# A change to a kernel

A Trainium2 kernel in raw Bass. Each change is traced through the code before it is run; then its result is given, and at the end why.

## The inputs

From the reference program:

~~~python
D_MODEL = 1024
BATCH = 1
SEQ = 1024
DEPTH = 1
N_META = 16
CHUNK = 128
Q_BLOCK = 128
PAD = CHUNK - N_META
D_SSD = 2 * D_MODEL
SSD_HEAD_DIM = 64
H_SSD = D_SSD // SSD_HEAD_DIM
SSD_GROUPS = 4
D_STATE = 128
CONV_K = 4
CONV_DIM = D_SSD + 2 * SSD_GROUPS * D_STATE
H_ATT = 16
ATT_HEAD_DIM = 64
D_ATT = H_ATT * ATT_HEAD_DIM
N_COLS = D_SSD + CONV_DIM + H_SSD + D_ATT + 3 * D_ATT + H_ATT + 2 * D_MODEL
EPS = 1e-6
PLE_DIM = 256
HEAD_DIM = 64
DIFF_HEADS = 4
DIFF_QK = 2 * HEAD_DIM
DIFF_V = 2 * HEAD_DIM
DIFF_WIDTH = DIFF_HEADS * DIFF_V
DIL_HEADS = 8
DIL_WIDTH = DIL_HEADS * HEAD_DIM
DIL_PATTERNS = ((128, 1), (512, 4), (2048, 16))
MIX_WIDTH = DIFF_WIDTH + DIL_WIDTH
NORM_EPS = 1e-6
MASK_VALUE = -1e30
IN_SPLIT_SIZES = (
    DIFF_HEADS * DIFF_QK,
    DIFF_HEADS * DIFF_QK,
    DIFF_WIDTH,
    DIL_WIDTH,
    DIL_WIDTH,
    DIL_WIDTH,
    MIX_WIDTH,
)
IN_WIDTH = sum(IN_SPLIT_SIZES)
_drawn_inputs = setup_inputs
def setup_inputs(seed=0):
    out = dict(first_inputs(seed))
    for name, value in second_inputs(seed + 1).items():
        if name != "x":
            out[name + "_2"] = value
    return out
def setup_inputs(seed=0):
    import zlib
    import numpy as np
    out = dict(_drawn_inputs(seed))
    spreads = {}
    factors = {'mix_norm_g_2': 6.635,
     'diff_q_norm_g_2': 8.0,
     'diff_k_norm_g_2': 8.0,
     'lambda_q1_2': 6.07,
     'lambda_k1_2': 4.399,
     'lambda_k2_2': 3.909,
     'diff_sub_norm_g_2': 8.0,
     'dil_q_norm_g_2': 8.0,
     'dil_k_norm_g_2': 8.0,
     'ple_norm_g_2': 8.0}
    for name, (base, spread) in spreads.items():
        noise = np.random.default_rng([zlib.crc32(name.encode()), seed]).standard_normal(out[name].shape)
        drawn = base * np.exp(spread * noise) if base else spread * noise
        out[name] = __import__('jax').numpy.asarray(drawn.astype(out[name].dtype))
    for name, factor in factors.items():
        out[name] = (out[name] * factor).astype(out[name].dtype)
    return out
~~~

## The kernel

This version passes the check below. Parts that the changes do not touch are left out, as marked.

~~~python
import concourse.bass as bass
from concourse import mybir
from contextlib import ExitStack
import math
F32 = mybir.dt.float32
F32R = mybir.dt.float32r
BF16 = mybir.dt.bfloat16
ALU = mybir.AluOpType
ACT = mybir.ActivationFunctionType
P = 128
D = 1024
T = 1024
META = 16
L = META + T
KT = D // P
CH = T // P
# ... lines 17 to 56 left out
        last = gemm_k(nc, out, w_hi, w_lo, a_hi(k), a_lo(k), k, kk)
# ... lines 58 to 61 left out
class Weights:
    def __init__(self, nc, ctx, src):
        self.nc, self.src, self.base = nc, src, -2
        self.raw = ctx.enter_context(nc.sbuf_tensor("w_raw", [P, 2, KT, P], F32))
        self.hi = ctx.enter_context(nc.sbuf_tensor("w_hi", [P, 2, KT, P], F32R))
        self.lo = ctx.enter_context(nc.sbuf_tensor("w_lo", [P, 2, KT, P], F32R))
# ... lines 68 to 72 left out
        self.ready = s("split")
# ... lines 74 to 77 left out
    def load(self, eng, i, per, n):
        m = i * per + (self.base + n + 2)
        eng.wait_ge(self.raw_free, m + 1)
        src = self.src[bass.ds(m, 1)].rearrange("a p k -> (a p) k")
# ... lines 82 to 96 left out
def norm_phase(nc, K, name, xT, cols, pieces, gain, u_hi, u_lo, keep=None):
    C = cols
    with ExitStack() as ctx:
        sq = ctx.enter_context(nc.sbuf_tensor(name + "_sq", [P, 2, C], F32))
        rs = ctx.enter_context(nc.sbuf_tensor(name + "_rs", [P, C], F32))
        rt = ctx.enter_context(nc.sbuf_tensor(name + "_rt", [P, C], F32))
        un = ctx.enter_context(nc.sbuf_tensor(name + "_un", [P, 2, C], F32))
# ... lines 104 to 108 left out
        ps = K.psum
# ... lines 110 to 119 left out
        def _(act):
# ... lines 121 to 125 left out
            for j, (a, b) in enumerate(pieces):
                nc.scalar.activation(rt[:, a:b], ps[:, 512 * j:512 * j + b - a], ACT.Sqrt, scale=1.0 / D,
                                     bias=K.eps[:, 0:1]).then_inc(rooted, 1)
# ... lines 129 to 156 left out
def load_phase(nc, K, xT):
    with ExitStack() as ctx:
# ... lines 159 to 163 left out
        ms = s("eps_set")
        block = ctx.enter_context(nc.Block())
        ps = K.psum
        halves = ctx.enter_context(nc.sbuf_tensor("halves_f32", [P, 6 * P], F32))
        consts = [(halves, K.d["halves"]), (K.ident, K.d["ident"]), (K.tri, K.d["tri"]), (K.gains, K.d["gains"]), (K.pairs, K.d["pairs"])]
        @block.sync
        def _(sp):
            for dst, src in consts:
                sp.dma_start(dst[:, :], src).then_inc(const_in, 16)
            for c in range(CH + 1):
                n = META if c == 0 else P
                src = K.d["meta"] if c == 0 else K.d["x"][0, P * (c - 1):P * c, :]
# ... lines 176 to 205 left out
        def _(act):
            for c in range(CH + 1):
                a, b = chunk_cols(c)
                for h in range(2):
                    u = 2 * c + h
                    act.wait_ge(turned, u + 1)
                    bank = ps[:, 512 * (u % 4):512 * (u % 4) + 512].rearrange("p (f n) -> p f n", f=4)
                    nc.scalar.activation(xT[:, 4 * h:4 * h + 4, a:b], bank[:, :, 0:b - a], ACT.Copy).then_inc(copied, 1)
def small_phase(nc, K, u_hi, u_lo, sm):
    NCH = CH + 1
    with ExitStack() as ctx:
# ... lines 217 to 233 left out
        w_in, w_split, proj, V, A, G, X, pemm, st, rows = (s("dtf_" + n) for n in
            ["loaded", "wsplit", "projected", "dve", "act", "pool", "x", "pe", "stored", "rows"])
        block = ctx.enter_context(nc.Block())
        ps = K.psum
# ... lines 238 to 300 left out
        def _(dve):
# ... lines 302 to 314 left out
            tt, ts = nc.vector.tensor_tensor, nc.vector.tensor_scalar
# ... lines 316 to 356 left out
def ssd_phase(nc, K, u_hi, u_lo, sm):
    NCH, NP = CH + 1, 6 * 3
    with ExitStack() as ctx:
# ... lines 360 to 382 left out
        h_ok, t_ok, y_ok, y1_ok = s("h"), s("t"), s("y"), s("y1")
# ... lines 384 to 387 left out
        ps = K.psum
        bank = lambda n, w=512: ps[:, 512 * n:512 * n + w]
# ... lines 390 to 496 left out
        def _(act):
# ... lines 498 to 501 left out
            with act.Fori(0, GROUPS) as g:
# ... lines 503 to 537 left out
                for h in range(2):
                    nc.scalar.activation(rms[:, 512 * h:512 * (h + 1)], bank(2 + h), ACT.Sqrt, scale=1.0 / 512,
                                         bias=K.eps[:, 0:1]).then_inc(rooted, 1)
# ... lines 541 to 544 left out
        def _(dve):
# ... lines 546 to 548 left out
            with dve.Fori(0, GROUPS) as g:
                ch = Chain(dve, dchain, 1 + 6 * 3 + 7 + 1, g)
                tt, stt = nc.vector.tensor_tensor, nc.vector.scalar_tensor_tensor
# ... lines 552 to 637 left out
def ssd_out_phase(nc, K):
    NY = 16
    with ExitStack() as ctx:
# ... lines 641 to 647 left out
        hi_ok, lo_ok, done, copied, stored = s("hi"), s("lo"), s("done"), s("copied"), [s("stored0"), s("stored1")]
        block = ctx.enter_context(nc.Block())
        ps = K.psum
# ... lines 651 to 728 left out
def least(eng, sem, n):
    if not isinstance(n, int) or n > 0:
        eng.wait_ge(sem, n)
def fox_phase(nc, K, u_hi, u_lo):
# ... lines 733 to 737 left out
    pieces = [[(0, 0, 144, 0), (1, 0, 272, 144)], [(2, 0, 400, 0), (3, 512, 528, 400)], [(3, 0, 512, 0)],
# ... lines 739 to 763 left out
    with ExitStack() as ctx:
# ... lines 765 to 768 left out
        vT, zT = sb("f_vT", [P, L]), sb("f_zT", [P, T])
        V = sb("f_v", [P, CH + 1, 3, 64])
        ncb = sb("f_decay", [P, 2, L])
        ek, eq = sb("f_keyrows", [P, 2, L], F32R), sb("f_queryrows", [P, T], F32R)
        mn = sb("f_max", [P, CH, P])
        junk = sb("f_junk", [P, 2, 512])
        pt = sb("f_exp", [P, 2, 2, 512])
        num, den = sb("f_num", [P, 512]), sb("f_den", [P, 512])
# ... lines 777 to 782 left out
        z_ok, den_ok, num_ok, y_ok = s("z"), s("den"), s("num"), s("y")
# ... lines 784 to 786 left out
        ps = K.psum
        ST, MX, OB, FB = 0, 1024, 2048, 3072
# ... lines 789 to 794 left out
        def _(sp):
            def lines(g, r):
                for j in range(2):
                    src = nc_src[g, j:j + 1] if isinstance(g, int) else nc_src[bass.ds(g, 1), j]
                    sp.dma_start(ncb[:, j], src.to_broadcast([P, L])).then_inc(nc_in, 16)
                for j in range(2):
                    src = row_src[g, j] if isinstance(g, int) else row_src[bass.ds(g, 1), j].rearrange("g a l -> (g a) l")
# ... lines 802 to 833 left out
        def _(pe):
# ... lines 835 to 853 left out
            def turn_values(p, r, u, more=True):
                g = (G0, G1, G2).index(u)
                free_bank(p, u, more)
                bank = bank_of(place(r, u, more), 512)
# ... lines 858 to 861 left out
            def scores(p, r, x):
                h, kb = units[x]
# ... lines 864 to 915 left out
            def values(p, x, more):
                h, kb = units[x]
# ... lines 918 to 973 left out
        def _(act):
            def empty(p, r, u, more=True):
                n = index(p, u, more)
                bank = lambda w: bank_of(place(r, u, more), w)
# ... lines 978 to 980 left out
                if u in (G0, G1, G2):
# ... lines 982 to 984 left out
                    src = bank(512)[0:rs, 0:P * m].rearrange("p (c t d) -> p c t d", c=m, t=2)
# ... lines 986 to 994 left out
            def exps(p, x):
                h, kb = units[x]
                n, q0 = rows(h, kb), first(h, kb) - 512 * h
                act.wait_ge(st_ok, p * NU + x + 1)
                act.wait_ge(pv_ok, p * NU + x - 1 + NU)
                src = ps[0:n, ST:ST + 1024].rearrange("p (j c) -> p j c", j=2)
                nc.scalar.activation(pt[0:n, x % 2, :, q0:512], src[:, :, q0:512], ACT.Exp, scale=0.125).then_inc(exp_ok, 1)
# ... lines 1002 to 1065 left out
        def _(dve):
# ... lines 1067 to 1088 left out
            def finish(p, h):
                dve.wait_ge(den_ok, p * 2 + h + 1)
                nc.vector.tensor_tensor(num[:, :], num[:, :], den[:, :], ALU.mult).then_inc(num_ok, 1)
                dve.wait_ge(num_ok, p * 2 + h + 1)
                dve.wait_ge(z_ok, p + 1)
                dve.wait_ge(stored[h], p * 16 + 16)
                nc.vector.tensor_tensor(yt[:, h], num[:, :], zT[:, 512 * h:512 * h + 512], ALU.mult).then_inc(y_ok, 1)
# ... lines 1096 to 1122 left out
            dve.sem_inc(y_ok, 2)
# ... lines 1124 to 1126 left out
            nc.vector.memset(mn[:, :, :], 0.0).then_inc(cleared, 1)
# ... lines 1128 to 1140 left out
def merge_phase(nc, K, u_hi, u_lo):
    with ExitStack() as ctx:
# ... lines 1143 to 1148 left out
        bias = sb("m_bias", [P, 2 * KT])
# ... lines 1150 to 1154 left out
        ps = K.psum
# ... lines 1156 to 1162 left out
        def _(sp):
            sp.dma_start(bias[:, :], K.d["gate_bias"]).then_inc(b_in, 16)
# ... lines 1165 to 1194 left out
        def _(act):
# ... lines 1196 to 1199 left out
            for k in range(KT):
                act.wait_ge(y_in[k % 2], 16 * (k // 2 + 1))
                nc.scalar.activation(y_hi[:, k], raw[:, k % 2], ACT.Copy).then_inc(hi_ok, 1)
# ... lines 1203 to 1206 left out
            for f in range(KT):
                for n in range(2):
                    for h in range(2):
# ... lines 1210 to 1214 left out
                        nc.scalar.activation((sa if n else sg)[:, 512 * h:512 * (h + 1)], ps[:, 1024 * n + 512 * h:1024 * n + 512 * (h + 1)],
                                             ACT.Sigmoid, bias=bias[:, KT * n + f:KT * n + f + 1]).then_inc(sig_ok, 1)
# ... lines 1217 to 1247 left out
def linear_phase(nc, K, name, src, dst, add=False):
    with ExitStack() as ctx:
# ... lines 1250 to 1257 left out
        ps = K.psum
        @block.sync
        def _(sp):
            for k in range(2):
                W.load(sp, 0, 8, k)
            for k in range(KT):
                if k >= 4:
                    sp.wait_ge(lo_ok, k - 3)
                sp.dma_start(raw[:, k % 4], src[k]).then_inc(a_in[k % 4], 16)
# ... lines 1267 to 1294 left out
        def _(act):
            for k in range(KT):
                act.wait_ge(a_in[k % 4], 16 * (k // 4 + 1))
                nc.scalar.activation(a_hi[:, k], raw[:, k % 4], ACT.Copy).then_inc(hi_ok, 1)
            for u in range(2 * KT):
# ... lines 1300 to 1304 left out
                nc.scalar.activation(dst[:, u // 2, 512 * (u % 2):512 * (u % 2 + 1)], ps[:, 512 * (u % 8):512 * (u % 8 + 1)],
                                     ACT.Copy).then_inc(copied, 1)
        @block.vector
        def _(dve):
# ... lines 1309 to 1311 left out
            if add:
                dve.wait_ge(back_in, 16)
                for u in range(2 * KT):
                    dve.wait_ge(unit, u + 1)
                    at = dst[:, u // 2, 512 * (u % 2):512 * (u % 2 + 1)]
                    nc.vector.tensor_tensor(at, at, ps[:, 512 * (u % 8):512 * (u % 8 + 1)], ALU.add).then_inc(copied, 1)
def residual_phase(nc, K, o, gain, xr):
    with ExitStack() as ctx:
        sb = lambda n, sh, dt=F32: ctx.enter_context(nc.sbuf_tensor(n, sh, dt))
        sq, rs = sb("r_sq", [P, 2, T]), sb("r_rs", [P, T])
# ... lines 1322 to 1326 left out
        ps = K.psum
# ... lines 1328 to 1331 left out
        def _(act):
            for k in range(KT):
                if k >= 2:
                    act.wait_ge(summed, k - 1)
                nc.scalar.activation(sq[:, k % 2], o[:, k], ACT.Square).then_inc(squared, 1)
            act.wait_ge(summed, KT)
            for h in range(2):
                nc.scalar.activation(rs[:, 512 * h:512 * (h + 1)], ps[:, 512 * h:512 * (h + 1)], ACT.Sqrt, scale=1.0 / D,
                                     bias=K.eps[:, 0:1]).then_inc(rooted, 1)
# ... lines 1341 to 1349 left out
        def _(dve):
# ... lines 1351 to 1356 left out
            for k in range(POOL, KT):
                dve.wait_ge(scaled, k + 1)
                nc.vector.tensor_tensor(xr[:, k], xr[:, k], o[:, k], ALU.add).then_inc(added, 1)
        @block.gpsimd
        def _(pool):
            pool.wait_ge(x_in, 16)
            for k in range(POOL):
                pool.wait_ge(scaled, k + 1)
                nc.gpsimd.tensor_tensor(xr[:, k], xr[:, k], o[:, k], ALU.add).then_inc(added_pool, 1)
def mixers_phase(nc, K, u_hi, u_lo):
    PASSES, DIFF, U, SPAN = 8, 4, 16, 2 * T - P
    diff = lambda p: p < DIFF
    GK0, GK1, GQ0, GQ1, GV0, GV1, GZ0, GZ1 = range(8)
    HK, HQ, HV, HZ = range(4)
    sums_of = {3: GK0, 4: GK1, 5: GQ0, 7: GQ1}
# ... lines 1372 to 1381 stand in the diff
        if x == 1 and p >= 1 and diff(p - 1):
            out.append(("N", p - 1, 1))
        if x == 9 and p >= 0 and diff(p):
            out.append(("N", p, 0))
        if q < PASSES:
            if x in sums_of:
                out.append(("S", q, sums_of[x]))
            if x == 12:
                out.append(("T", q, 0))
            if x == 14:
                out.append(("E", q, 0))
        return out
    number = {}
    for p in range(-1, PASSES):
# ... lines 1396 to 1398 left out
    roots = {it: n for n, it in enumerate(it for it in number if it[0] in "SN")}
    nexts = lambda p, x: 16 * p + x + 1 if 0 <= 16 * p + x + 1 < 16 * PASSES else None
    def pieces(p, x):
        if x < 5 and p >= 0:
            return [(p, 11 + x)]
        return [(p + 1, a) for a in first_pieces.get(x, [])] if p + 1 < PASSES else []
    with ExitStack() as ctx:
# ... lines 1406 to 1411 left out
        vT, zT = sb("vT", [P, 2, 512]), sb("zT", [P, 3, 512])
        pt = sb("exp", [P, 3, 2, 512])
        S = sb("biased", [P, 2, T])
        sq, un = sb("sq", [P, 2, 512]), sb("un", [P, 2, 512])
        mn, eq, ek = sb("maxrows", [P, 2, 4, P]), sb("queryrows", [P, 2, 512], F32R), sb("keyrows", [P, P], F32R)
        num, den = sb("num", [P, 512]), sb("den", [P, 512])
        par = sb("par", [P, 2, 3])
        mx, nm, ls, ln, inv = (sb(n, [P, 2, 8, 2]) for n in ("max", "negmax", "sum", "logsum", "invsum"))
        lse, lseh = sb("lse", [P, 8]), sb("lse_hi", [P, 8], F32R)
        s = lambda n: semaphore(nc, ctx, "a_" + n)
        const_ok, cleared, par_in, strip_in = s("const"), s("cleared"), s("par_in"), [s("strip_in0"), s("strip_in1")]
        gfull, gfree, sfull, sfree = s("proj_full"), s("proj_free"), s("small_full"), s("small_free")
        sq_ok, rs_ok, rs_c, un_ok, hi_ok, lo_ok = s("squared"), s("rs"), s("rs_chain"), s("scaled"), s("hi"), s("lo")
        mx_full, ttr_ok, neg_ok, qexp_ok, ln_ok, lse_c, mn_ok = (s(n) for n in
# ... lines 1426 to 1440 stand in the diff
                eng.wait_ge(sem, n)
        @block.sync
        def _(sp):
            sp.dma_start(par[:, 0], K.d["par_diff"]).then_inc(par_in, 16)
            sp.dma_start(par[:, 1], K.d["par_dil"]).then_inc(par_in, 16)
            def load_strips(q):
                least(sp, add_ok, 16 * (q - 1))
                for j in range(1 if diff(q) else 2):
                    src = K.d["strips"][q if diff(q) else DIFF + 2 * (q - DIFF) + j]
                    sp.dma_start(strips[:, q % 2, j], src).then_inc(strip_in[q % 2], 16)
            def store(p, h):
                n = 2 * p + h
                sp.wait_ge(y_ok, n + 1)
# ... lines 1454 to 1456 left out
            for p in range(-1, PASSES):
# ... lines 1458 to 1460 left out
                if q < PASSES:
# ... lines 1462 to 1464 left out
                if q < PASSES:
# ... lines 1466 to 1468 left out
                    store(p, 0)
                if q + 1 < PASSES:
                    W.load(sp, 0, 0, 4 * q + 4)
            store(PASSES - 1, 1)
            for i in range(3):
# ... lines 1474 to 1484 stand in the diff
                    at = slice(512 * g, 512 * g + 512)
                    hi, lo = k_hi[:, q % 2, at], k_lo[:, q % 2, at]
                    least(pool, st_ok, 16 * (q - 1))
                else:
# ... lines 1489 to 1495 stand in the diff
                nc.gpsimd.tensor_tensor(lo, un[:, c % 2], hi.bitcast(F32), ALU.subtract).then_inc(lo_ok, 1)
# ... lines 1497 to 1505 stand in the diff
                        W.split(pool, 0, 0, 4 * p + 3)
                    if x in (4, 8, 12) and q < PASSES:
                        W.split(pool, 0, 0, 4 * q + x // 4 - 1)
        @block.tensor
        def _(pe):
            def project(q, g, k):
                n = 8 * q + g
                a = 512 * (g % 2)
                if k == 0:
                    least(pe, gfree, n - 1)
                    if g % 2 == 0:
                        W.wait(pe, 0, 0, 4 * q + g // 2)
                w = g // 2 % 2
                last = gemm_k(nc, gbank(n), W.hi[:, w], W.lo[:, w], u_hi[:, k, a:a + 512], u_lo[:, k, a:a + 512], k)
                if k == KT - 1:
                    last.then_inc(gfull, 1)
# ... lines 1522 to 1545 stand in the diff
                pe.wait_ge(lo_ok, 4 * q + (3 if i < 4 else 4))
                least(pe, ttr_ok, 16 * q + a)
                least(pe, sfree, before)
                qs, ks = ((2 * q + i // 4) % 3, slice(P * (i % 4), P * (i % 4) + P)), slice(512 * f, 512 * f + 512)
                terms = [(q_hi, k_hi), (q_hi, k_lo), (q_lo, k_hi)] if diff(q) else [(q_hi, k_hi)]
                for t, (qa, ka) in enumerate(terms):
                    for j in range(2):
                        r = slice(64 * j, 64 * j + 64)
                        last = nc.tensor.matmul(ps[:, MX + 512 * j:MX + 512 * j + 512], qa[r, qs[0], qs[1]], ka[r, q % 2, ks],
                                                start=(t == 0), stop=(t == len(terms) - 1))
                last.then_inc(mx_full, 1)
            def scores(X):
                p, h, kb = X // 16, X % 16 // 8, X % 8
                if X % 16 == 0:
                    pe.wait_ge(lo_ok, 4 * p + 4)
                if X % 8 == 0:
                    pe.wait_ge(sfree, number[("E", p, h)] + 1)
                least(pe, add_ok, X)
                out = lambda j: ps[:, ST + 512 * j:ST + 512 * j + 512]
                ks, qs = slice(P * kb, P * kb + P), (2 * p + h) % 3
                for t, (ka, qa) in enumerate([(k_hi, q_hi), (k_hi, q_lo), (k_lo, q_hi)]):
                    for j in range(2):
                        r = slice(64 * j, 64 * j + 64)
                        nc.tensor.matmul(out(j), ka[r, p % 2, ks], qa[r, qs], start=(t == 0), stop=False)
                for j in range(2):
                    r = slice(64 * j, 64 * j + 64)
                    last = nc.tensor.matmul(out(j), ek[r, :], eq[r, h], start=False, stop=True)
                last.then_inc(st_ok, 1)
            def values(X):
# ... lines 1575 to 1580 stand in the diff
                    pe.wait_ge(w_ok, X + 1)
                    last = nc.tensor.matmul(ps[:, OB + 512 * h:OB + 512 * h + 512], V[:, kb, 2:4].rearrange("p t d -> p (t d)"),
                                            pt[:, X % 3, 0], start=(kb == 0), stop=(kb == 7))
                else:
                    pe.wait_ge(exp_ok, X + 1)
                    for j in range(2):
                        last = nc.tensor.matmul(ps[:, OB + 512 * j:OB + 512 * j + 512], V[:, kb, j:j + 2].rearrange("p t d -> p (t d)"),
                                                pt[:, X % 3, j], start=(kb == 0), stop=(kb == 7))
                last.then_inc(pv_ok, 1)
            pe.wait_ge(const_ok, 2)
            before = done = 0
            for p in range(-1, PASSES):
                q = p + 1
# ... lines 1594 to 1612 stand in the diff
                        values(16 * p + x)
        @block.scalar
        def _(act):
            def empty(q, g):
                n = 8 * q + g
# ... lines 1618 to 1620 left out
                if g <= GQ1:
                    c = 4 * q + g
                    least(act, un_ok, c - 1)
                    nc.scalar.activation(sq[:, g % 2], gbank(n), ACT.Square).then_inc(sq_ok, 1)
                    least(act, lo_ok, c - 1)
                    nc.scalar.activation(un[:, g % 2], gbank(n), ACT.Copy).then_inc(gfree, 1)
                elif g <= GV1:
# ... lines 1628 to 1634 stand in the diff
                    least(act, stored[m % 3], 16 * (m // 3))
                    nc.scalar.activation(zT[:, m % 3], gbank(n), ACT.Copy).then_inc(gfree, 1)
            def serve(it):
# ... lines 1638 to 1664 stand in the diff
            def row_sums(q, i):
                act.wait_ge(neg_ok, 8 * q + i + 1)
                for j in range(2):
                    nc.scalar.activation(S[:, j], S[:, j], ACT.Exp, bias=nm[:, q % 2, i, j:j + 1],
                                         accum_out=ls[:, q % 2, i, j:j + 1]).then_inc(qexp_ok, 1)
            def logs(q, h):
                act.wait_ge(qexp_ok, 16 * q + 8 * h + 8)
                i = slice(4 * h, 4 * h + 4)
                nc.scalar.activation(ln[:, q % 2, i], ls[:, q % 2, i], ACT.Ln).then_inc(ln_ok, 1)
                act.wait_ge(ln_ok, 2 * (2 * q + h) + 1)
                nc.scalar.activation(inv[:, q % 2, i], ln[:, q % 2, i], ACT.Exp, scale=-1.0).then_inc(ln_ok, 1)
            def copy_out(p, h):
# ... lines 1677 to 1680 left out
                if diff(p):
                    o = b if h else a
                    nc.scalar.activation(den[:, :], o, ACT.Square)
                    nc.scalar.activation(num[:, :], o, ACT.Copy).then_inc(o_ok, 1)
                else:
# ... lines 1686 to 1688 left out
                    nc.scalar.activation(num[64:P, :], b[64:P], ACT.Copy).then_inc(o_ok, 1)
# ... lines 1690 to 1697 left out
            for p in range(-1, PASSES):
                q = p + 1
                for x in range(U):
                    X = nexts(p, x)
                    if x == 0 and p >= 1:
# ... lines 1703 to 1716 stand in the diff
                    for n, a in pieces(p, x):
                        if a % 2 == 1 and diff(n):
                            row_sums(n, a // 2)
                    if x == 15 and q < PASSES:
                        gates(q)
            copy_out(PASSES - 1, 1)
        @block.vector
        def _(dve):
            tt, stt = nc.vector.tensor_tensor, nc.vector.scalar_tensor_tensor
            def add(X):
                p, h, kb = X // 16, X % 16 // 8, X % 8
                dve.wait_ge(st_ok, X + 1)
                least(dve, pv_ok, X - 2)
                o = strip_at(kb, 512 * h)
                strip = strips[:, p % 2, 0:1, o:o + 512].to_broadcast([P, 2, 512]) if diff(p) else strips[:, p % 2, :, o:o + 512]
                tt(pt[:, X % 3], ps[:, ST:ST + 1024].rearrange("p (j c) -> p j c", j=2), strip, ALU.add).then_inc(add_ok, 1)
            def scale(q, g):
                c = 4 * q + g
# ... lines 1735 to 1744 stand in the diff
                if a == 0:
                    dve.wait_ge(strip_in[q % 2], strips_by(q))
                if f == 0 and (diff(q) or (q == DIFF and a == 0)):
                    least(dve, qexp_ok, 16 * q + 2 * i)
                if not diff(q) and a % 8 == 0:
                    dve.wait_ge(sfull, number[("E", q - 1, a // 8)] + 1)
                    if q == DIFF:
                        nc.vector.memset(mn[:, a // 8, :, 1:P:64], 0.0)
                if f == 1:
                    dve.wait_ge(ttr_ok, 16 * q + a)
                o = strip_at(i, 512 * f)
                for j in range(2):
                    m = mx[:, q % 2, i, j:j + 1] if diff(q) else mn[:, i // 4, i % 4, 64 * j:64 * j + 1]
                    last = nc.vector.tensor_tensor_reduce(out=S[:, j, 512 * f:512 * f + 512], in0=ps[:, MX + 512 * j:MX + 512 * j + 512],
                                                          in1=strips[:, q % 2, 0 if diff(q) else j, o:o + 512], scale=0.125,
                                                          scalar=m if f else -3e38, op0=ALU.add, op1=ALU.max, accum_out=m)
                last.then_inc(ttr_ok, 1)
                if f == 1 and diff(q):
                    dve.wait_ge(ttr_ok, 16 * q + a + 1)
                    nc.vector.tensor_scalar(nm[:, q % 2, i], mx[:, q % 2, i], -1.0, None, ALU.mult).then_inc(neg_ok, 1)
            def weigh(X):
                dve.wait_ge(exp_ok, X + 1)
                stt(pt[:, X % 3, 0], pt[:, X % 3, 1], K.neglam[:, 0:1], pt[:, X % 3, 0], ALU.mult, ALU.add).then_inc(w_ok, 1)
            strips_by = lambda q: 16 * sum(1 if diff(i) else 2 for i in range(q % 2, q + 1, 2))
            def lse_rows(q, h):
                n = 2 * q + h
                dve.wait_ge(ln_ok, 2 * n + 2)
                i = slice(4 * h, 4 * h + 4)
                tt(inv[:, q % 2, i], inv[:, q % 2, i], ls[:, q % 2, i], ALU.mult).then_inc(lse_c, 1)
                dve.wait_ge(lse_c, 4 * n + 1)
                stt(ln[:, q % 2, i], inv[:, q % 2, i], -1.0, ln[:, q % 2, i], ALU.add, ALU.add).then_inc(lse_c, 1)
                dve.wait_ge(lse_c, 4 * n + 2)
                rows, high = lse[:, :].rearrange("p (i j) -> p i j", j=2), lseh[:, :].rearrange("p (i j) -> p i j", j=2)
                tt(rows, mx[:, q % 2, i], ln[:, q % 2, i], ALU.add).then_inc(lse_c, 1)
                dve.wait_ge(lse_c, 4 * n + 3)
                nc.vector.tensor_copy(high, rows).then_inc(lse_c, 1)
                dve.wait_ge(lse_c, 4 * n + 4)
                if q:
                    dve.wait_ge(sfull, number[("E", q - 1, h)] + 1)
                nc.vector.tensor_copy(mn[:, h, :, 0:P:64], high.bitcast(F32)).then_inc(mn_ok, 1)
                tt(mn[:, h, :, 1:P:64], rows, high.bitcast(F32), ALU.subtract).then_inc(mn_ok, 1)
                dve.wait_ge(mn_ok, 2 * n + 2)
            def invert(p, h, part):
# ... lines 1788 to 1800 stand in the diff
                    dve.wait_ge(inv_ok, 2 * (n - 2 * DIFF) + 2)
                    tt(num[:, :], num[:, :], den[:, :], ALU.mult).then_inc(num_ok, 1)
                dve.wait_ge(num_ok, n + 1)
                dve.wait_ge(z_ok, n + 1)
                tt(zT[:, m], num[:, :], zT[:, m], ALU.mult).then_inc(y_ok, 1)
            nc.vector.memset(halves[:, :], -0.5 * EPS)
            nc.vector.memset(ek[:, :].bitcast(F32), 0.0)
            nc.vector.memset(mn[:, :, :, :], 0.0).then_inc(cleared, 1)
# ... lines 1809 to 1815 left out
            for p in range(-1, PASSES):
                q = p + 1
                for x in range(U):
                    X = nexts(p, x)
                    if X is not None:
                        add(X)
                    if p >= 1 and not diff(p - 1) and x in (1, 2):
# ... lines 1823 to 1831 stand in the diff
                    for n, a in pieces(p, x):
# ... lines 1833 to 1842 stand in the diff
def lambda_phase(nc, K):
    LAM0 = 0.8 - 0.6 * math.exp(0.0)
    with ExitStack() as ctx:
        sb = lambda n, sh: ctx.enter_context(nc.sbuf_tensor("lam_" + n, sh, F32))
        v, pr, e, par = sb("v", [P, 4, 64]), sb("pr", [P, 2, 64]), sb("e", [P, 2]), sb("par", [P, 3])
# ... lines 1848 to 1855 left out
        def _(act):
            act.wait_ge(V, 2)
            nc.scalar.activation(e[:, :], e[:, :], ACT.Exp).then_inc(A, 1)
# ... lines 1859 to 1869 left out
def final_phase(nc, K, u_hi, u_lo, xr):
    with ExitStack() as ctx:
# ... lines 1872 to 1885 left out
        ps = K.psum
        out = K.d["out"][0].rearrange("(c p) (f n) -> f p c n", p=P, n=P)
        def back(act, f):
            for h in range(2):
# ... lines 1890 to 1892 left out
                nc.scalar.activation(ot[:, f % 2, 4 * h:4 * h + 4].rearrange("p c n -> p (c n)"),
                                     ps[:, 2048 + 512 * h:2048 + 512 * (h + 1)], ACT.Copy).then_inc(copied, 1)
# ... lines 1895 to 1954 left out
        def _(act):
            for g in range(2):
                act.wait_ge(pturn, 4 * g + 4)
                for k in range(2):
                    nc.scalar.activation(pT[:, k, 512 * g:512 * (g + 1)], ps[:, 3072 + 512 * k:3072 + 512 * (k + 1)], ACT.Copy).then_inc(p_ok, 1)
            act.wait_ge(p_ok, 4)
            nc.scalar.activation(p_hi[:, :, :], pT[:, :, :], ACT.Copy).then_inc(p_hi_ok, 1)
# ... lines 1962 to 1973 left out
        def _(dve):
            dve.wait_ge(p_hi_ok, 1)
            nc.vector.tensor_tensor(p_lo[:, :, :], pT[:, :, :], p_hi[:, :, :].bitcast(F32), ALU.subtract).then_inc(p_lo_ok, 1)
            for f in range(KT):
# ... lines 1978 to 1981 left out
                nc.vector.tensor_tensor(xr[:, f], xr[:, f], gate[:, :], ALU.add).then_inc(sum_ok, 1)
def program(nc, d, s):
    K = Kernel(d, s)
    with ExitStack() as top:
        sb = lambda n, sh, dt=F32: top.enter_context(nc.sbuf_tensor(n, sh, dt))
        K.psum = top.enter_context(nc.psum_tensor("psum", [P, 4096], F32))
        K.ident, K.tri, K.ones = sb("ident", [P, P]), sb("tri", [P, P]), sb("ones", [P, P])
        K.eps = sb("eps", [P, 1])
        K.pairs = sb("pairs", [P, P])
        K.neglam, K.outgain = sb("neglam", [P, 1]), sb("outgain", [P, 1])
        K.gains = sb("gains", [P, 4 * KT])
        K.W = Weights(nc, top, K.d["w_all"])
# ... lines 1994 to 2054 left out
def kernel(**inputs):
# ... lines 2056 to 2080 left out
    halves = np.stack([np.eye(P, dtype=np.float32), later.T, later]).reshape(3, 2, 64, P).transpose(2, 0, 1, 3).reshape(64, 6 * P)
# ... lines 2082 to 2128 left out
~~~

## The check

Each version is built for the chip and then run in the instruction-level simulator with its race detector on. The run must end, and the outputs must be finite and agree with the reference within bounds. A version can fail by a data race, a semaphore race, a deadlock, NaN or inf, wrong values, a read of memory that it has not written, or a refusal by the build. The simulator fills memory that was never written with NaN and refuses most reads of bytes that still belong to an earlier tile.

## Change 1, to the kernel above

~~~diff
--- before.py
+++ after.py
@@ -1372,10 +1372,10 @@
     normed_at = {4: GK0, 5: GK1, 6: GQ0, 8: GQ1}
     shares = [5, 5, 5, 5, 4, 4, 4, 4, 4, 3, 3, 3, 3, 4, 4, 4]
     share = [[divmod(i, KT) for i in range(sum(shares[:x]), sum(shares[:x + 1]))] for x in range(U)]
-    first_pieces = {8: [0], 9: [1, 2], 10: [3], 11: [4, 5], 12: [6, 7], 13: [8], 14: [9], 15: [10]}
+    first_pieces = {7: [0], 8: [1], 9: [2], 10: [3], 11: [4, 5], 12: [6, 7], 13: [8], 14: [9], 15: [10]}
     def smalls(p, x):
         q, out = p + 1, []
-        if x == 0 and p >= 0:
+        if x == 2 and p >= 0:
             out.append(("T", p, 1))
         if x == 6 and p >= 0:
             out.append(("E", p, 1))
@@ -1426,15 +1426,19 @@
             ["keys_full", "max", "negmax", "sums", "logsum", "lse_chain", "maxrows"])
         st_ok, add_ok, exp_ok, w_ok, pv_ok = (s(n) for n in ["scores", "added", "exp", "w", "values"])
         o_ok, den_ok, den_c, inv_ok, num_ok, y_ok, z_ok = (s(n) for n in ["o_copied", "den", "den_chain", "inverted", "num", "y", "z"])
-        root_c, half_step, step_ok = (s(n) for n in ["root_chain", "half_step", "newton"])
+        root_c, step_ok = s("root_chain"), s("newton")
         stored = [s(f"stored{i}") for i in range(3)]
         block = ctx.enter_context(nc.Block())
         ps = K.psum
         ST, MX, OB, GB = 0, 1024, 2048, 3072
         gbank = lambda n: ps[:, GB + 512 * (n % 2):GB + 512 * (n % 2) + 512]
-        small = ps[:, MX:MX + 512]
-        ms = vT[:, 1]
+        own = lambda p: p < DIFF
+        bank_at = lambda p, x: (OB + 512 * (x < 8)) if own(p) else MX
+        placed = {it: bank_at(p, x) for p in range(-1, PASSES) for x in range(U) for it in smalls(p, x)}
+        small = lambda it: ps[:, placed[it]:placed[it] + 512]
+        ms = lambda it: vT[:, (it[2] if it[0] == "S" else 1 - it[2]) % 2]
         halves = sb("minus_half_eps", [P, 1])
+        y2 = lambda it: sq[:, 1] if it[0] == "N" else vT[:, 0] if it[2] == GQ1 else den[:, :]
         strip_at = lambda i, c: T - P - P * i + c
         def least(eng, sem, n):
             if n > 0:
@@ -1474,11 +1478,6 @@
                 sp.wait_ge(stored[i], 16 * len(range(i, 2 * PASSES, 3)))
         @block.gpsimd
         def _(pool):
-            def newton(it, y, ready, n):
-                pool.wait_ge(ready, n)
-                nc.gpsimd.tensor_tensor(ms, ms, y, ALU.mult).then_inc(half_step, 1)
-                pool.wait_ge(half_step, roots[it] + 1)
-                nc.gpsimd.tensor_tensor(ms, ms, y, ALU.mult).then_inc(step_ok, 1)
             def split_rows(q, g):
                 c = 4 * q + g
                 if g in (GK0, GK1):
@@ -1489,7 +1488,6 @@
                     n = 2 * q + g - GQ0
                     hi, lo = q_hi[:, n % 3], q_lo[:, n % 3]
                     least(pool, st_ok, 16 * (q - 1) + (8 if g == GQ1 else 0))
-                newton(("S", q, g), sq[:, g % 2], rs_ok, c + 1)
                 pool.wait_ge(un_ok, c + 1)
                 nc.gpsimd.tensor_copy(hi, un[:, c % 2]).then_inc(hi_ok, 1)
                 pool.wait_ge(hi_ok, c + 1)
@@ -1497,9 +1495,6 @@
             for p in range(-1, PASSES):
                 q = p + 1
                 for x in range(U):
-                    for kind, n, h in smalls(p, x - 1) if x else []:
-                        if kind == "N":
-                            newton(("N", n, h), den[:, :], den_ok, 2 * n + h + 1)
                     if q < PASSES and x in normed_at:
                         split_rows(q, normed_at[x])
                     if x == 0 and p >= 0:
@@ -1522,24 +1517,26 @@
             def extra(it, done):
                 kind, q, g = it
                 least(pe, sfree, number[it])
-                least(pe, ttr_ok, done)
+                if placed[it] == MX:
+                    least(pe, ttr_ok, done)
+                bank = small(it)
                 if kind == "S":
                     pe.wait_ge(sq_ok, 4 * q + g + 1)
-                    last = nc.tensor.matmul(small, K.pairs[:, :], sq[:, g % 2], start=True, stop=True)
+                    last = nc.tensor.matmul(bank, K.pairs[:, :], sq[:, g % 2], start=True, stop=True)
                 if kind == "N":
                     pe.wait_ge(o_ok, 2 * q + g + 1)
-                    last = nc.tensor.matmul(small, K.ones[:, :], den[:, :], start=True, stop=True)
+                    last = nc.tensor.matmul(bank, K.ones[:, :], den[:, :], start=True, stop=True)
                 if kind == "T":
                     pe.wait_ge(gfree, 8 * q + GV0 + g + 1)
                     for m in range(4):
-                        last = nc.tensor.transpose(small[:, P * m:P * m + P], vT[:, g, P * m:P * m + P], K.ident[:, :])
+                        last = nc.tensor.transpose(bank[:, P * m:P * m + P], vT[:, g, P * m:P * m + P], K.ident[:, :])
                 if kind == "E":
                     if diff(q):
                         pe.wait_ge(mn_ok, 4 * q + 2 * g + 2)
                     else:
                         pe.wait_ge(ttr_ok, 16 * q + 8 * g + 8)
                     for m in range(4):
-                        last = nc.tensor.transpose(small[:, P * m:P * m + P], mn[:, g, m], K.ident[:, :])
+                        last = nc.tensor.transpose(bank[:, P * m:P * m + P], mn[:, g, m], K.ident[:, :])
                 last.then_inc(sfull, 1)
             def keys(q, a, before):
                 i, f = a // 2, a % 2
@@ -1575,6 +1572,8 @@
                 p, h, kb = X // 16, X % 16 // 8, X % 8
                 if kb in (0, 4):
                     pe.wait_ge(sfree, number[("T", p, kb // 4)] + 1)
+                if kb == 0 and h == 1 and own(p):
+                    pe.wait_ge(sfree, number[("S", p + 1, GQ1)] + 1)
                 if kb == 0:
                     least(pe, o_ok, 2 * p + h - (1 if diff(p) else 0))
                 if diff(p):
@@ -1594,19 +1593,25 @@
                 for x in range(U):
                     X = nexts(p, x)
                     gemms = share[x] if q < PASSES else []
+                    late = [it for it in smalls(p, x) if it[0] == "E" and x == 6 and own(p)]
                     for it in smalls(p, x):
-                        extra(it, done)
-                        before += 1
+                        if it not in late:
+                            extra(it, done)
+                            before = 0 if own(p) else number[it] + 1
                     if X is not None:
                         scores(X)
-                    cut = 2 if smalls(p, x) else 1
+                    todo = pieces(p, x)
+                    wait_last = x == 7 or (smalls(p, x) and not own(p))
+                    if todo and not wait_last:
+                        keys(*todo[0], before)
+                        done += 1
+                        todo = todo[1:]
                     for n, (g, k) in enumerate(gemms):
-                        if n == cut:
-                            for qa in pieces(p, x)[:1]:
-                                keys(*qa, before)
-                                done += 1
+                        if n == 2:
+                            for it in late:
+                                extra(it, done)
                         project(q, g, k)
-                    for qa in pieces(p, x)[1 if gemms else 0:]:
+                    for qa in todo:
                         keys(*qa, before)
                         done += 1
                     if p >= 0:
@@ -1628,7 +1633,7 @@
                     least(act, sfull, number[("T", q - 1, g - GV0)] + 1 if q else 0)
                     act.wait_ge(un_ok, 4 * q + 4)
                     if g == GV1 and q and diff(q - 1):
-                        act.wait_ge(y_ok, 2 * q - 1)
+                        act.wait_ge(den_c, 2 * q - 1)
                     nc.scalar.activation(vT[:, g - GV0], gbank(n), ACT.Copy).then_inc(gfree, 1)
                 else:
                     m = 2 * q + g - GZ0
@@ -1638,27 +1643,38 @@
                 kind, q, g = it
                 act.wait_ge(sfull, number[it] + 1)
                 if kind == "S":
-                    least(act, un_ok, 4 * q + g)
+                    if g >= GQ0:
+                        act.wait_ge(un_ok, 4 * q + g - 1)
                     if g == GK0 and q >= 2 and diff(q - 2):
-                        act.wait_ge(y_ok, 2 * q - 2)
-                    inverse_root(it, sq[:, g % 2], 64, rs_ok)
+                        act.wait_ge(den_c, 2 * q - 2)
+                    halve(it, 64)
                 if kind == "N":
                     if g == 0 and q + 1 < PASSES:
                         act.wait_ge(un_ok, 4 * q + 8)
-                    inverse_root(it, den[:, :], P, den_ok)
+                    halve(it, P)
                 if kind == "T":
                     least(act, pv_ok, 16 * (q - 1) + (12 if g == 0 else 16))
-                    src = small.rearrange("p (c t d) -> p c t d", c=4, t=2)
+                    src = small(it).rearrange("p (c t d) -> p c t d", c=4, t=2)
                     nc.scalar.activation(V[:, 4 * g:4 * g + 4, 2:4] if diff(q) else V[:, 4 * g:4 * g + 4, 0:3:2], src, ACT.Copy).then_inc(sfree, 1)
                 if kind == "E":
                     least(act, st_ok, 16 * (q - 1) + 8 + 8 * g)
-                    nc.scalar.activation(eq[:, g], small, ACT.Copy, scale=-8.0).then_inc(sfree, 1)
-            def inverse_root(it, y, n, done):
-                nc.scalar.activation(ms, small, ACT.Identity, scale=-0.5 / n, bias=halves[:, 0:1]).then_inc(sfree, 1)
+                    nc.scalar.activation(eq[:, g], small(it), ACT.Copy, scale=-8.0).then_inc(sfree, 1)
+            def halve(it, n):
+                nc.scalar.activation(ms(it), small(it), ACT.Identity, scale=-0.5 / n, bias=halves[:, 0:1]).then_inc(sfree, 1)
+            def inverse_root(it):
+                kind, q, g = it
+                y, done, n = (sq[:, g % 2], rs_ok, roots[it]) if kind == "S" else (den[:, :], den_ok, roots[it])
                 act.wait_ge(sfree, number[it] + 1)
-                nc.scalar.activation(y, ms, ACT.Ln, scale=-2.0).then_inc(root_c, 1)
-                act.wait_ge(root_c, roots[it] + 1)
-                nc.scalar.activation(y, y, ACT.Exp, scale=-0.5).then_inc(done, 1)
+                nc.scalar.activation(y, ms(it), ACT.Ln, scale=-2.0).then_inc(root_c, 1)
+                act.wait_ge(root_c, 2 * n + 1)
+                nc.scalar.activation(y, y, ACT.Exp, scale=-0.5).then_inc(root_c, 1)
+                act.wait_ge(root_c, 2 * n + 2)
+                least(act, step_ok, n)
+                if kind == "S" and g == GQ1:
+                    act.wait_ge(un_ok, 4 * q + 3)
+                if kind == "S" and g == GK0 and q >= 2:
+                    act.wait_ge(num_ok, 2 * q - 2)
+                nc.scalar.activation(y2(it), y, ACT.Square).then_inc(done, 1)
             def exps(X):
                 act.wait_ge(add_ok, X + 1)
                 nc.scalar.activation(pt[:, X % 3], pt[:, X % 3], ACT.Exp, scale=0.125).then_inc(exp_ok, 1)
@@ -1703,14 +1719,21 @@
                         copy_out(p - 1, 1)
                     if x == 8 and p >= 0:
                         copy_out(p, 0)
-                    for it in smalls(p, x):
-                        serve(it)
-                    if X is not None:
-                        exps(X)
                     if x == 5 and p >= 0 and diff(p):
                         logs(p, 1)
                     if x == 13 and q < PASSES and diff(q):
                         logs(q, 0)
+                    late = [it for it in smalls(p, x) if it[0] == "E" and x == 6 and own(p)]
+                    for it in smalls(p, x):
+                        if it not in late:
+                            serve(it)
+                    if X is not None:
+                        exps(X)
+                    for it in late:
+                        serve(it)
+                    for it in smalls(p, x):
+                        if it[0] in "SN":
+                            inverse_root(it)
                     for g, k in share[x]:
                         if k == KT - 1 and q < PASSES:
                             empty(q, g)
@@ -1735,10 +1758,12 @@
                 dve.wait_ge(rs_ok, c + 1)
                 t = 1 if g <= GK1 else 0
                 gain = par[:, 0 if diff(q) else 1, t:t + 1]
+                it = ("S", q, g)
+                tt(ms(it), ms(it), y2(it), ALU.mult).then_inc(step_ok, 1)
                 stt(un[:, g % 2], un[:, g % 2], gain, sq[:, g % 2], ALU.mult, ALU.mult).then_inc(rs_c, 1)
+                dve.wait_ge(step_ok, roots[it] + 1)
                 dve.wait_ge(rs_c, c + 1)
-                dve.wait_ge(step_ok, roots[("S", q, g)] + 1)
-                stt(un[:, g % 2], ms, 1.5, un[:, g % 2], ALU.add, ALU.mult).then_inc(un_ok, 1)
+                stt(un[:, g % 2], ms(it), 1.5, un[:, g % 2], ALU.add, ALU.mult).then_inc(un_ok, 1)
             def maxima(q, a):
                 i, f = a // 2, a % 2
                 dve.wait_ge(mx_full, 16 * q + a + 1)
@@ -1788,13 +1813,16 @@
                 dve.wait_ge(o_ok, 2 * p + h + 1)
                 c = slice(256 * part, 256 * part + 256)
                 nc.vector.reciprocal(den[:, c], den[:, c]).then_inc(inv_ok, 1)
+            def root_step(p, h):
+                n, it = 2 * p + h, ("N", p, h)
+                dve.wait_ge(den_ok, n + 1)
+                tt(ms(it), ms(it), y2(it), ALU.mult).then_inc(step_ok, 1)
+                dve.wait_ge(step_ok, roots[it] + 1)
+                stt(den[:, :], ms(it), 1.5, den[:, :], ALU.add, ALU.mult).then_inc(den_c, 1)
             def finish(p, h):
                 n = 2 * p + h
                 m = n % 3
                 if diff(p):
-                    dve.wait_ge(den_ok, n + 1)
-                    dve.wait_ge(step_ok, roots[("N", p, h)] + 1)
-                    stt(den[:, :], ms, 1.5, den[:, :], ALU.add, ALU.mult).then_inc(den_c, 1)
                     dve.wait_ge(den_c, n + 1)
                     stt(num[:, :], num[:, :], K.outgain[:, 0:1], den[:, :], ALU.mult, ALU.mult).then_inc(num_ok, 1)
                 else:
@@ -1823,9 +1851,17 @@
                         invert(p - 1, 1, x - 1)
                     if p >= 0 and not diff(p) and x in (9, 10):
                         invert(p, 0, x - 9)
-                    if p >= 1 and x == (2 if diff(p - 1) else 3):
+                    if x == 5 and p >= 0 and diff(p):
+                        lse_rows(p, 1)
+                    if x == 13 and q < PASSES and diff(q):
+                        lse_rows(q, 0)
+                    if p >= 1 and x == 2 and diff(p - 1):
+                        root_step(p - 1, 1)
+                    if p >= 1 and x == 3:
                         finish(p - 1, 1)
-                    if p >= 0 and x == (10 if diff(p) else 11):
+                    if p >= 0 and x == 10 and diff(p):
+                        root_step(p, 0)
+                    if p >= 0 and x == 14:
                         finish(p, 0)
                     if q < PASSES and x in normed_at:
                         scale(q, normed_at[x])
@@ -1833,10 +1869,6 @@
                         maxima(n, a)
                     if X is not None and diff(X // 16):
                         weigh(X)
-                    if x == 5 and p >= 0 and diff(p):
-                        lse_rows(p, 1)
-                    if x == 13 and q < PASSES and diff(q):
-                        lse_rows(q, 0)
             for part in range(2):
                 invert(PASSES - 1, 1, part)
             finish(PASSES - 1, 1)
~~~

### Trace

1. Hunks in order.
   - `first_pieces`: keys piece 0 moves to x=7 and piece 1 to x=8; piece 2 stays at x=9.
   - `smalls`: T(p,1) moves from x=0 to x=2.
   - Semaphore `half_step` goes.
   - `small`, `ms` and the new `y2` become functions of the item. Small results use OB banks in trips p<4 and MX otherwise; `ms` is a half of vT; `y2` is sq[:,1], vT[:,0] or den.
   - Pool loses `newton`.
   - PE: conditional `ttr_ok`, a new `sfree` wait in `values`, a late E at x=6, keys before the gemms.
   - ACT: GV1 and GK0 wait on `den_c`; `halve` and `inverse_root` split; `root_c` steps by two; a Square is added; `logs` comes earlier.
   - DVE: the Newton multiply in `scale` and in `root_step`; `finish` at x=3 and x=14; `lse_rows` earlier.

2. Timetable. Cumulative shares are 5,10,15,20,24,28,32,36,40,43,46,49,52,56,60,64. Group ends fall at x=1,3,4,6,8,11,13,15, so GV0 is emptied at x=8 and GV1 at x=11. Small items per trip: N(p-1,1) x=1, T(p,1) x=2, S x=3,4,5, E(p,1) x=6, S(GQ1) x=7, N(p,0) x=9, T(q,0) x=12, E(q,0) x=14. ACT serves them in that order. The late list holds only x=6, which has one item, so `sfree` counts still match `number`.

3. Does a small clear an open accumulation in OB? In own trips x<8 gives bank OB+512 while `values` (h=0) accumulates in OB; x>=8 gives OB while h=1 accumulates in OB+512. `first_mm` clears one 2 KiB bank only, as the Trainium skill's PSUM page states, so the open group survives.

4. Bank handovers.
   - N(p-1,1) waits `o_ok` 2p, so copy_out(p-1,1) has left OB+512.
   - N(p,0) waits `o_ok` 2p+1 for OB.
   - The later smalls chain through `sfree, number[it]`.
   - Values(16p+8) restarts OB+512 after `number[("S", p + 1, GQ1)] + 1`.
   - Values(16p) restarts OB after scores(16p), which waited for E(p,0).
   - Trip 0 has no N, and its OB+512 held only served items.
   - At p=4 values need `o_ok` 8, and scores(64) waited for E(4,0). The rotation holds at the switch too.

5. MX from trip 4 on: N(3,1) waits `ttr_ok, done`, and every later key waits `sfree` at `before = number[it]+1`. At p=4, x=0 `before` is 0, and no small has yet used MX. Correct.

6. vT halves, the riskiest sharing. V(q,1) lies in vT[:,1] from x=11 to T at x=2 of the next trip.
   - N(p-1,1) at x=1 uses index 1-1=0, whose V was transposed at x=12 (served before).
   - GK0 (half 0) waits `den_c` 2q-2; root_step(q-2,1) has n=2q-3 and makes it 2q-2.
   - GK1 (half 1) comes after ACT served T(p,1).
   - GQ0 waits `un_ok` 4q+1 and GQ1 4q+2, the last users of their halves.
   - y2 of GQ1 is vT[:,0]; `un_ok` 4q+3 precedes its Square, and GV0's copy waits 4q+4.
   - N(p,0) writes vT[:,1] after `un_ok` 4p+8; GV1 waits `den_c` 2q-1, the count root_step(q-1,0) gives.

   Every reuse has a line.

7. sq[:,1] as y2 of N. For N(p,0), `un_ok` 4p+8 closes the previous reader. For N(p-1,1), the previous reader is `root_step(p-1,0)`, closed by `least(act, step_ok, n)` before the Square. GK1's empty at x=3 overwrites sq[:,1] after serve(GK0) at the same x has waited `den_c`. Trip 4 (q=5): diff(3) is true, so the wait is there.

8. den as y2 of GK0, GK1, GQ0. Could it overwrite what `finish(p-1,1)` needs? `act.wait_ge(num_ok, 2 * q - 2)` equals n+1 for n=2q-3, and num_ok is posted by the op that reads den, in both branches. GK1 and GQ0 wait `step_ok` n. copy_out(p,0) at x=8 follows `un_ok` 4q+3 on ACT. N(p,0)'s den survives from x=10 to x=14, since no S item falls there.

9. Counts. `root_c` gains two per item and is awaited at 2n+1 and 2n+2. `step_ok` has DVE only as its source, with the order N, GK0, GK1, GQ0, GQ1, N matching `roots`. rs_ok and den_ok are posted once per item by the Square, after Exp has completed. DVE waits `step_ok` roots+1 before reading ms again, so its same-engine read is covered. No count drifts.

10. Formula: ms=-x/2, y=x^-0.5, y2=y*y, then (ms*y2+1.5)*y. That is the same Newton step as two multiplies by y. All operands are fp32 SBUF, except that halve reads PSUM on ACT, which is legal.

11. Removed Pool waits: newton's `rs_ok` wait guarded its own use of sq; split_rows still waits `un_ok`, `st_ok` and `hi_ok`. V reuse at T(p,1) still has `pv_ok` 16p, and values kb=4 waits its sfree.

12. Deadlock around earlier keys.
   - keys(q,0) at x=7 needs `lo_ok` 4q+3, from Pool at x=6, fed by DVE at x=6 and ACT at x=5. It is issued after the gemms.
   - keys(q,1) at x=8 needs maxima(q,0) at DVE x=7; that needs `qexp_ok` 16q, complete by x=4.
   - keys 4 and 5 at x=11: maxima(4) needs row_sums(1), at ACT x=10.
   - a=8 at x=13 needs row_sums(3) from x=12.
   - ACT waiting `num_ok` at x=3 meets DVE finish at x=3, which needs den_c (x=2), or `inv_ok` (x=1 and 2) if trip p-1 is not diff, and nothing later from ACT.

13. lse_rows before maxima: at x=13 `logs` heads the ACT trip and needs row sums through a=7, at x=12. At x=5 it needs a=15, at x=4. The late E at x=6 waits `mn_ok` from DVE x=5, and scores(16p+8) comes at x=7. No cycle.

14. finish(p,0) at x=14: the zT slot is refilled by GZ1's empty at x=15, which waits `stored`. Sync then issues W.load(4q+4) after store(p,0); its weights are wanted only in the next trip. The exact place of `load_strips(q)` in the sync stream is left out; DVE now wants the strips at x=7. The printed wait, add_ok 16p, is met in trip p-1. The waits at the head of `copy_out` are left out too.

15. Weighing: no printed line gives a fault. The riskiest new access is den as y2 of GK0, closed by `num_ok` 2q-2; next is vT[:,1] for N(p,0), closed by `den_c` 2q-1 at GV1. What is left is the unprinted strip load and copy_out waits. A pass is forecast.

Verdict before the run: it passes the check (chance of passing: 85 in 100).

### Result

The version passed the check. It also gave the right result on a Trainium2 chip.

## Why change 1 passed

A near version deadlocked:

~~~text
DeadlockException: Deadlock detected!
simulate(): machine quiescent with 19 timeline(s) still parked — deadlock:
  Core 0: PE waits for ACT, ACT waits for PE.
  The program has branches, so an instruction said to be still to come may never run.
  Core 0: PE is stuck at I-10474 (Matmult, kernel.py:1551): a_small_free (Sem117) is 4 and must be >= 45. ACT I-14832 (Activation, kernel.py:1658) would add 1, but comes 10 instructions after I-14816, where ACT is stuck; 67 more instructions would add to it.
  Core 0: ACT is stuck at I-14816 (EventSemaphore, just befo
~~~

From that version to this one:

~~~diff
--- before.py
+++ after.py
@@ -1588,5 +1588,5 @@
                 last.then_inc(pv_ok, 1)
             pe.wait_ge(const_ok, 2)
-            before, done = sum(1 for it in placed if placed[it] != MX), 0
+            before = done = 0
             for p in range(-1, PASSES):
                 q = p + 1
@@ -1598,5 +1598,5 @@
                         if it not in late:
                             extra(it, done)
-                            before += 0 if own(p) else 1
+                            before = 0 if own(p) else number[it] + 1
                     if X is not None:
                         scores(X)
~~~

The place that could break most easily is the count `keys` waits for in `least(pe, sfree, before)`. It must cover every small already put in MX and none that comes later. `placed` gives OB banks to every small in trips -1 to 3 and MX from trip 4. This version starts at `before = done = 0` and sets `before = 0 if own(p) else number[it] + 1`, so own trips skip the wait. From N(3,1), which is number 45, keys wait for 46.

The near version started at `sum(1 for it in placed if placed[it] != MX)`. That is 6 for trip -1 (four S, T, E), 9 for trip 0 and 10 each for trips 1 to 3, or 45. Its first keys, in trip -1 at x=7, thus wanted 45 when only the four S items had been issued. The message says the same: `a_small_free` "is 4 and must be >= 45". ACT frees the fifth only at T(0,0), x=12, and is itself parked, likely on a projection PE has yet to issue; the printed message breaks off there. The in-order PE queue cannot pass the wait.

The rule comes from the code and the message: a wait must not count increments whose producers sit behind it.

The trace in hindsight. The forecast was right. Step 5 decided it: "every later key waits `sfree` at `before = number[it]+1`", with 0 at p=4, x=0. Step 4 closes the bank handovers that let own trips skip that wait. One clause is false: step 4 says "Trip 0 has no N". Trip 0 has no N(p-1,1) at x=1, but `smalls` gives it N(0,0) at x=9, in bank OB, where step 4's own wait `o_ok` 2p+1 covers it, so the forecast does not suffer. Step 12 traced the deadlock risks of the earlier keys through `lo_ok`, `ttr_ok` and `qexp_ok` but did not put the `sfree` threshold beside them, which is where the near version stopped; step 5's numbers supply it. Step 14 rested on left-out sync lines and on the left-out head of `copy_out`. The pass settles those doubts for the simulator, and the chip run gave the right result too.

To carry over. When results on one shared semaphore are split between PSUM banks, recompute each wait's threshold at its first use and at the switch trip: it must cover the last item that used the bank, unless an earlier wait of the same engine already does, and no item issued after the wait.
